# A change to a kernel

A Trainium2 kernel in raw Bass. Each change is traced through the code before it is run; then its result is given, and at the end why.

## The inputs

From the reference program:

~~~python
D_MODEL = 1024
BATCH = 1
SEQ = 256
DEPTH = 2
GRID_W = 64
CTX_LEN = 256
EPS = 1e-6
D_FF = 2816
LRU_WIDTH = 512
LRU_HEADS = 8
LRU_HEAD_DIM = LRU_WIDTH // LRU_HEADS
CONV_WIDTH = 4
CONV_LEFT = 2
RG_C = 8.0
MLP_GROUPS = 4
MLP_GROUP_DIM = 128
MLP_WIDTH = MLP_GROUPS * MLP_GROUP_DIM
CHUNK = 128
ROWS_PER_CHUNK = CHUNK // GRID_W
MIX_WIDTH = LRU_WIDTH + MLP_WIDTH
IN_PROJ_WIDTH = 2 * LRU_WIDTH + 2 * MLP_WIDTH
N_MOD = 9
kernel_name = "hybrid_rglru_chunkmlp_macaron_dit"
_drawn_inputs = setup_inputs
def setup_inputs(seed: int = 0) -> dict:
    key = jax.random.key(seed)
    ks = jax.random.split(key, 32)
    f32 = jnp.float32
    def nrm(k, shape, s):
        return jax.random.normal(k, shape, f32) * s
    def gain(k, shape):
        return 1.0 + 0.02 * jax.random.normal(k, shape, f32)
    u = jax.random.uniform(ks[20], (DEPTH, 2, LRU_WIDTH), f32, minval=0.9, maxval=0.999)
    a0 = u ** (1.0 / RG_C)
    lru_lambda = jnp.log(a0) - jnp.log1p(-a0)
    return {
        "x": nrm(ks[0], (BATCH, SEQ, D_MODEL), 1.0),
        "c": nrm(ks[1], (BATCH, D_MODEL), 1.0),
        "ctx": nrm(ks[2], (BATCH, CTX_LEN, D_MODEL), 1.0),
        "c_ctx": nrm(ks[3], (D_MODEL,), 1.0),
        "w_ada": nrm(ks[4], (DEPTH, D_MODEL, N_MOD * D_MODEL), 0.5 * D_MODEL ** -0.5),
        "b_ada": nrm(ks[5], (DEPTH, N_MOD * D_MODEL), 0.02),
        "ffn1_norm_g": gain(ks[6], (DEPTH, D_MODEL)),
        "ffn1_w_in": nrm(ks[7], (DEPTH, D_MODEL, 2 * D_FF), D_MODEL ** -0.5),
        "ffn1_w_out": nrm(ks[8], (DEPTH, D_FF, D_MODEL), D_FF ** -0.5),
        "mix_norm_g": gain(ks[9], (DEPTH, D_MODEL)),
        "w_in_mix": nrm(ks[10], (DEPTH, D_MODEL, IN_PROJ_WIDTH), D_MODEL ** -0.5),
        "lru_conv_w": nrm(ks[11], (DEPTH, CONV_WIDTH, LRU_WIDTH), CONV_WIDTH ** -0.5),
        "lru_conv_b": nrm(ks[12], (DEPTH, LRU_WIDTH), 0.02),
        "lru_w_r": nrm(ks[13], (DEPTH, 2, LRU_HEADS, LRU_HEAD_DIM, LRU_HEAD_DIM), LRU_HEAD_DIM ** -0.5),
        "lru_b_r": nrm(ks[14], (DEPTH, 2, LRU_WIDTH), 0.02),
        "lru_w_i": nrm(ks[15], (DEPTH, 2, LRU_HEADS, LRU_HEAD_DIM, LRU_HEAD_DIM), LRU_HEAD_DIM ** -0.5),
        "lru_b_i": nrm(ks[16], (DEPTH, 2, LRU_WIDTH), 0.02),
        "lru_lambda": lru_lambda,
        "sgu_norm_g": gain(ks[17], (DEPTH, MLP_WIDTH)),
        "sgu_w": nrm(ks[18], (DEPTH, MLP_GROUPS, CHUNK, CHUNK), CHUNK ** -0.5),
        "sgu_b": nrm(ks[19], (DEPTH, MLP_GROUPS, CHUNK), 0.02),
        "w_out_mix": nrm(ks[21], (DEPTH, MIX_WIDTH, D_MODEL), MIX_WIDTH ** -0.5),
        "ffn2_norm_g": gain(ks[22], (DEPTH, D_MODEL)),
        "ffn2_w_in": nrm(ks[23], (DEPTH, D_MODEL, 2 * D_FF), D_MODEL ** -0.5),
        "ffn2_w_out": nrm(ks[24], (DEPTH, D_FF, D_MODEL), D_FF ** -0.5),
        "final_norm_g": gain(ks[25], (D_MODEL,)),
    }
def setup_inputs(seed=0):
    import zlib
    import numpy as np
    out = dict(_drawn_inputs(seed))
    spreads = {}
    factors = {'ffn1_norm_g': 8.0,
     'mix_norm_g': 3.915,
     'lru_b_r': 37.353,
     'lru_b_i': 32.555,
     'sgu_norm_g': 8.0,
     'sgu_b': 8.0,
     'ffn2_norm_g': 8.0,
     'final_norm_g': 7.949,
     'lru_conv_b': 3.174}
    for name, (base, spread) in spreads.items():
        noise = np.random.default_rng([zlib.crc32(name.encode()), seed]).standard_normal(out[name].shape)
        drawn = base * np.exp(spread * noise) if base else spread * noise
        out[name] = __import__('jax').numpy.asarray(drawn.astype(out[name].dtype))
    for name, factor in factors.items():
        out[name] = (out[name] * factor).astype(out[name].dtype)
    return out
~~~

## The kernel

This version passes the check below. Parts that the changes do not touch are left out, as marked.

~~~python
import math
from contextlib import ExitStack
import numpy as np
import concourse.bass as bass
from concourse import mybir
F32 = mybir.dt.float32
F32R = mybir.dt.float32r
ACT = mybir.ActivationFunctionType
ALU = mybir.AluOpType
AX_X = mybir.AxisListType.X
P = 128
D = 1024
KD = D // P
SEQ = 256
T = 512
DFF = 2816
KF = DFF // P
DEPTH = 2
LT = 4
# ... lines 20 to 39 left out
GATE_LAG = 3
# ... lines 41 to 94 left out
def build(nc, x_t, params, head_w, ada_w, weights, gate_w, sgu_w, sgu_b, out):
    with ExitStack() as ctx:
        def sb(name, shape, dt=F32, scope=ctx):
            return scope.enter_context(nc.sbuf_tensor(name, shape, dt))
        def sem(name):
            return ctx.enter_context(nc.semaphore(name))
        res = sb("res", [P, KD, T])
        with ExitStack() as down_scope:
            down_acc = [sb(f"down_acc{i}", [P, 2, D], F32, down_scope) for i in range(2)]
        with ExitStack() as end_scope:
            final = sb("final", [P, KD, SEQ], F32, end_scope)
        z_hi = sb("z_hi", [P, KD, T], F32R)
        z_lo = sb("z_lo", [P, KD, T], F32R)
# ... lines 108 to 111 left out
        def behind_slot(name, *tiles):
            sb(f"before_{name}", [P, SLOT + NARROW_AT])
            made = [sb(*tile) for tile in tiles]
            room = P - NARROW_AT - sum(-(-math.prod(shape[1:]) // 8) * 8 for _, shape in tiles)
# ... lines 116 to 121 left out
        lam_t, = behind_slot("w_hi3", ("lam_t", [P, 6, DEPTH * 2 * LT]))
        ada_sums, half_b = behind_slot("w_lo0", ("ada_sums", [P, 4, 2 * KD]), ("half_b", [P, 2, DEPTH * 2 * LT]))
# ... lines 124 to 131 left out
        scr = sb("scr", [P, 3, T])
# ... lines 133 to 136 left out
        with ExitStack() as head_scope:
            ada_head = sb("ada_head", [P, KD, KD * 2 * P], F32, head_scope)
            head_sq = sb("head_sq", [P, KD, T], F32, head_scope)
        with ExitStack() as up_scope:
            sb("up_h_hi", [P, KF - 4, T], F32, up_scope)
            up_acc = [sb("up_acc0", [P, 2, D], F32, up_scope)]
            sb("up_h_lo", [P, KF - 4, T], F32, up_scope)
            up_acc.append(sb("up_acc1", [P, 2, D], F32, up_scope))
        with ExitStack() as ffn_scope:
            h_hi = sb("h_hi", [P, KF, T], F32R, ffn_scope)
            h_lo = sb("h_lo", [P, KF, T], F32R, ffn_scope)
        with ExitStack() as y_scope:
            y_hi = sb("y_hi", [P, KD, T], F32R, y_scope)
            y_lo = sb("y_lo", [P, KD, T], F32R, y_scope)
        with ExitStack() as y_scope:
            sb("y_before", [P, 34 * T - 16], F32, y_scope)
            y_hi_alone = sb("y_hi_alone", [P, KD, SEQ], F32R, y_scope)
            y_lo_alone = sb("y_lo_alone", [P, KD, SEQ], F32R, y_scope)
        def over(name):
            with ExitStack() as scope:
                return sb(name, [P, SLOT], F32R, scope)
        ahead_hi, ahead_lo = [None] * 3, [None] * 3
        ahead_hi[1] = over("w_hi_row5")
        l_s = sb("l_s", [P, 4, T])
        ahead_lo[1] = over("w_lo_row5")
        l_q = sb("l_q", [P, 4, T])
        ahead_hi[2] = over("w_hi_row6")
        l_bx = sb("l_bx", [P, 4, T])
        ahead_lo[2] = over("w_lo_row6")
        l_a = sb("l_a", [P, 4, T])
        y_lru = sb("y_lru", [P, LT, T])
        gl = sb("gl", [P, LT, T])
        with ExitStack() as y_scope:
            ahead_hi[0] = sb("w_hi_row4", [P, SLOT], F32R, y_scope)
            ahead_lo[0] = sb("w_lo_row4", [P, SLOT], F32R, y_scope)
        v_n = sb("v_n", [P, 4, 512])
        with ExitStack() as gate_scope:
            xc_swapped = sb("xc_swapped", [P, LT, T], F32, gate_scope)
# ... lines 175 to 181 stand in the diff
        bank = [ctx.enter_context(nc.psum_tensor(f"bank{i}", [P, 512], F32)) for i in range(8)]
        pa, po, p_ada, p_misc = bank[0:4], bank[4:6], bank[6], bank[7]
        x_bank = pa[0:3] + po[1:2]
        def ss_bank(n, s):
            return ((po[0], pa[3]) if n == 0 else (p_misc, po[0]))[s]
        def spread_bank(n, s):
            return ((po[1], pa[3]) if n == 0 else (po[1], p_misc))[s]
        raw_in = [sem(f"raw_in{i}") for i in range(RING)]
        ada_in = [sem(f"ada_in{i}") for i in range(ADA_RING)]
        hi_ready, lo_ready, slot_done = sem("hi_ready"), sem("lo_ready"), sem("slot_done")
        acc_first, acc_done = sem("acc_first"), sem("acc_done")
        halves_folded, quarters_folded = sem("halves_folded"), sem("quarters_folded")
        turned, summed, mods_ready = sem("turned"), sem("summed"), sem("mods_ready")
        head_in = [sem(f"head_in{i}") for i in range(KD)]
        head_sum, head_mm, head_turned = sem("head_sum"), sem("head_mm"), sem("head_turned")
        x_in = [sem(f"x_in{i}") for i in range(X_PIECES)]
        par_in, out_done, mix_in, bd_in = sem("par_in"), sem("out_done"), sem("mix_in"), sem("bd_in")
        const_ready, cvec_ready = sem("const_ready"), sem("cvec_ready")
        prepped, pool_chain, dve_chain, act_chain = sem("prepped"), sem("pool_chain"), sem("dve_chain"), sem("act_chain")
        silu_ready, hid_ready = sem("silu_ready"), sem("hid_ready")
        hid_hi_ready, hid_lo_ready = sem("hid_hi_ready"), sem("hid_lo_ready")
        res_ready, sq_ready, sqsum_ready = sem("res_ready"), sem("sq_ready"), sem("sqsum_ready")
        lat_done, res_lat_ready, sq_lat_ready = sem("lat_done"), sem("res_lat_ready"), sem("sq_lat_ready")
        total_ready = sem("total_ready")
        ss_done, var_ready, rstd_ready = sem("ss_done"), sem("var_ready"), sem("rstd_ready")
        bcast_done = sem("bcast_done")
        gain_ready, base_gain_ready = sem("gain_ready"), sem("base_gain_ready")
        log_ready, inverse_ready, inverse_copied = sem("log_ready"), sem("inverse_ready"), sem("inverse_copied")
        final_ready, final_last_ready = sem("final_ready"), sem("final_last_ready")
        zt_ready, z_hi_ready, z_ready = sem("zt_ready"), sem("z_hi_ready"), sem("z_ready")
        copy_ready, xc_ready, gate_mm = sem("copy_ready"), sem("xc_ready"), sem("gate_mm")
        ti_ready, exp_ready = sem("ti_ready"), sem("exp_ready")
        sqrt_ready, scan_ready = sem("sqrt_ready"), sem("scan_ready")
        gelu_ready, vvar_ready, vrstd_ready = sem("gelu_ready"), sem("vvar_ready"), sem("vrstd_ready")
        vn_ready, spatial_mm, zz_ready = sem("vn_ready"), sem("spatial_mm"), sem("zz_ready")
        y_ready, y_hi_ready, y_lo_ready = sem("y_ready"), sem("y_hi_ready"), sem("y_lo_ready")
        lam_ready, pad_zero = sem("lam_ready"), sem("pad_zero")
        swapped = [sem(f"swapped{t}") for t in range(LT)]
        block = ctx.enter_context(nc.Block())
        COLS = (slice(0, SEQ), slice(SEQ, T))
        LATENT, CONTEXT, BOTH = (COLS[0], COLS[0]), (COLS[1], COLS[1]), (slice(0, T), slice(0, T))
        ALONE = (COLS[0], slice(LAT0, LAT0 + SEQ))
        def all_of(n_streams):
            return BOTH if n_streams == 2 else ALONE
        def y_of(l):
            return (y_hi_alone, y_lo_alone, COLS[0]) if l == DEPTH - 1 else (y_hi, y_lo, slice(0, T))
        def y_count(l, k):
            return KD * l + Y_ORDER[l].index(k) + 1
        def row_cols(n, s):
            return COLS[s] if streams(dft(n)) == 2 else ALONE[1]
        HID0 = 2
        MODS0 = 1
        HID_LO0 = 1
        def dft(n):
# ... lines 236 to 241 stand in the diff
            return slice(HEAD * a, HEAD * a + HEAD)
        def halves(n):
            return sum(streams(dft(i)) for i in range(n))
        def ring_piece(at, t):
            m, k = divmod(t - at["first"], KD)
            return (at["mod"] + m, k) if 0 <= m < at["mods"] else None
        def turn_of(at, t):
            for m in range(at["mods"]):
                if t == min(at["first"] + KD * m + TURN_LAG, TURN_BY[DOWN_SLOTS if at["first"] == 0 else UP_SLOTS]):
                    return at["mod"] + m
            return None
        def acc_count(mod, k, st):
            return mod * 2 * (KD - 1) + (k - 1) * 2 + st + 1
        def quarter(g):
            first = (g % 2) * D + (g // 2) * 512
            return slice(first, first + 512)
        def acc_of(at, mod):
            return (down_acc if at["first"] == 0 else up_acc)[(mod - at["mod"]) % 2]
        def pieces(n):
            both = range(streams(dft(n)))
            return [(k, s) for k in range(KD) for s in both] if n == 0 else [(k, s) for s in both for k in range(KD)]
        def z_piece(n, k, s):
            return KD * halves(n) + pieces(n).index((k, s)) + 1
        def split_rows(n):
            return () if n == 0 or streams(dft(n)) == 1 else (6, 7) if n % 3 == 2 else (7,)
        def split_before(n):
            return sum(len(split_rows(i)) for i in range(n))
        def pool_sums(n):
            return sum(6 if len(split_rows(i)) == 1 else 5 for i in range(1, n + 1))
        def tail_bank(d, s, n):
            if n % 3 == 2 and d < 2:
                return (p_ada, p_misc)[d]
            if n == 3 * DEPTH - 1 and d in (4, 5):
                return pa[d - 4]
            return po[d % 2] if s == 0 or d not in split_rows(n) else pa[3] if d == KD - 1 else p_ada
        @block.sync
        def _(sp):
# ... lines 279 to 303 left out
            def swap_dma(l, q):
                if q < LT:
                    sp.wait_ge(xc_ready, LT * l + q + 1)
                    for a in range(2):
                        sp.dma_start(xc_swapped[head_rows(a), q, :], xc[head_rows(1 - a), q, :]).then_inc(swapped[q], 16)
# ... lines 309 to 367 left out
        def _(pe):
# ... lines 369 to 415 left out
            def spread_sums(dst, src, start, stop):
                return pe.matmul(dst[:, 0:SEQ], ones[:, 0:1].to_broadcast([P, P]), scr[:, src, 0:SEQ],
# ... lines 418 to 439 left out
            def first_slots(n, base, banks):
# ... lines 441 to 467 left out
                def row(k, s, slots):
                    c = columns_of(base + slots[0], k)
                    z = row_cols(n, s)
                    last = k == KD - 1 and s == both
# ... lines 472 to 480 left out
                    for q in slots:
                        m = pe.matmul(banks[q][:, COLS[s]], w_hi[:, q, c], z_lo[:, k, z], start=False,
                                      stop=last, skip_group_check=True)
                        if last:
# ... lines 485 to 578 left out
            def in_stage(l):
                at = AT[l, "in"]
                n = 3 * l + 1
                wl = SEQ if l == DEPTH - 1 else T
                sets = 2 if wl == SEQ else 1
                pe.wait_ge(hid_ready, HID0 + KF * (2 * l + 1))
                first_slots(n, at["slot"], x_bank[0:SIDE])
                for q in range(SIDE, IN_SLOTS):
# ... lines 587 to 603 left out
                    else:
                        dst = {0: x_bank, 2: (po * 2), 3: pa}[kind][t]
                        part = BOTH if kind == 0 or wl == T else LATENT
# ... lines 607 to 609 left out
                    if GATE_LAG <= q < GATE_LAG + 8:
                        u = q - GATE_LAG
# ... lines 612 to 618 left out
                        if u >= sets:
                            pe.wait_ge(ti_ready, 8 * l + u - sets + 1)
                        pe.wait_ge(swapped[t_], 32 * (l + 1))
                        for kind_, dst in enumerate(gate_banks(l, u)):
                            for a in range(2):
                                rows = head_rows(a ^ kind_)
                                m = pe.matmul(dst[head_rows(a), :], bd[rows, kind_ * 8 + d_ * 4 + t_, :], (xc, xc_swapped)[kind_][rows, t_, :],
                                              start=True, stop=True, tile_position=(HEAD * (a ^ kind_), HEAD * a), skip_group_check=True)
                        m.then_inc(gate_mm, 1)
                    for g in {12: (0, 1), 13: (2,), 14: (3,)}.get(q, ()):
                        if g < 2:
                            pe.wait_ge(ti_ready, 8 * (l + 1))
# ... lines 631 to 637 left out
            def out_stage(l):
                at = AT[l, "out"]
                n = 3 * l + 2
                ss = range(streams(SEQ if l == DEPTH - 1 else T))
# ... lines 642 to 646 left out
                def begin(d):
# ... lines 648 to 650 left out
                    elif l == DEPTH - 1 and d in (4, 5):
                        pe.wait_ge(y_ready, y_count(l, d))
                    elif l == DEPTH - 1:
# ... lines 654 to 709 left out
            throwaway(WARM_UP, p_ada, T)
# ... lines 711 to 713 left out
            throwaway(WARM_UP, p_ada, T)
# ... lines 715 to 729 left out
        def _(act):
# ... lines 731 to 756 left out
            def by_gain(d):
                g = C_GAIN + 3 * DEPTH * KD + d
                act.activation(res[:, d, 0:SEQ], res[:, d, 0:SEQ], ACT.Copy, scale=par[:, g:g + 1]).then_inc(gain_ready, 1)
            def root(n):
                act.wait_ge(ss_done, halves(n) + 1)
                act.activation(logarithm, ss_bank(n, 0)[:, 0:SEQ], ACT.Ln, bias=eps, scale=1.0 / D).then_inc(log_ready, 1)
                act.wait_ge(log_ready, n - 3 * DEPTH + 2)
                act.activation(spread_bank(n, 0)[:, 0:SEQ], logarithm, ACT.Exp, scale=-0.5).then_inc(inverse_ready, 1)
            def norm(n, base):
                if n == 3 * DEPTH:
                    root(n)
                    act.activation(inverse, logarithm, ACT.Exp, scale=-0.5).then_inc(inverse_copied, 1)
                    return
                def z_high(k, s):
                    act.wait_ge(zt_ready, z_piece(n, k, s))
                    act.activation(z_hi[:, k, row_cols(n, s)], scr[:, k % 3, COLS[s]], ACT.Identity,
                                   bias=n_shift[:, n, k, s:s + 1]).then_inc(z_hi_ready, 1)
                if not split_rows(n):
                    for k, s in pieces(n):
# ... lines 776 to 778 left out
                        if n == 0 and s == 1:
                            for q in {0: (1,), 1: (2,), 6: (3,)}.get(k, ()):
                                split_hi(q, q)
                        if n == 0 and s == 1 and k == 4:
                            act.wait_ge(lam_ready, 1)
                            act.activation(lam_t[:, 1, :], lam_t[:, 0, :], ACT.Exp, scale=-1.0).then_inc(lam_ready, 1)
# ... lines 785 to 810 left out
            def ring_acts(at, t):
                row = ring_piece(at, t)
                if row is not None and row[1] == 0:
# ... lines 814 to 817 left out
                    for st in range(2):
                        act.activation(acc_of(at, mod)[:, st, :], ada_raw[:, 0, :], ACT.Copy,
                                       scale=c_two[:, 0, st:st + 1]).then_inc(acc_first, 1)
# ... lines 821 to 853 left out
                    if n == 3 * DEPTH and q == 5:
                        load_log_and_exp()
                    if q % 3 == 2 and n == 3 * DEPTH:
                        act.wait_ge(sq_ready, KD * n + q // 3 + 1)
                        by_gain(q // 3)
                    ring_acts(at, q)
                norm(n, at["slot"] + DOWN_SLOTS)
            def weight_ahead(slot, i):
                act.wait_ge(raw_in[i], 16 * (slot // RING + 1))
                if i > 0:
                    act.wait_ge(scan_ready, 4 * (DEPTH - 1) + 3)
                act.activation(ahead_hi[i][:], raw[:, i, :], ACT.Copy).then_inc(hi_ready, 1)
            def in_stage(l):
                at = AT[l, "in"]
                wl = SEQ if l == DEPTH - 1 else T
                ns = wl // SEQ
                for q in range(IN_SLOTS):
                    act.wait_ge(slot_done, at["slot"] + q + 1)
                    kind, t = q // 4, q % 4
                    if kind == 0:
                        c = C_CONV + l * 5 * LT + t
                        act.activation(xc[:, t, :], x_bank[t][:], ACT.Identity, bias=par[:, c + 4 * LT:c + 4 * LT + 1],
                                       scale=par[:, c + 2 * LT:c + 2 * LT + 1])
                        if t >= 2:
                            act.wait_ge(xc_ready, 4 * l + t - 1)
                        act.activation(xpad[:, t % 2, :, 2:2 + SEQ], x_bank[t].rearrange("p (s n) -> p s n", s=2),
                                       ACT.Copy).then_inc(copy_ready, 1)
                    if kind == 2:
                        act.activation(gl[:, t, 0:wl], po[t % 2][:, 0:wl], ACT.Copy).then_inc(copy_ready, 1)
                    split_hi(at["slot"] + q + 4, q % 4)
                    if q == 2:
                        act.activation(warm[:], ones[:, 0:1], ACT.Exp)
                    if q == 9:
                        act.wait_ge(vrstd_ready, l + 1)
                        for m_ in range(wl // P):
# ... lines 889 to 916 stand in the diff
                            act.activation(gl[:, t_, 0:wl], gl[:, t_, 0:wl], ACT.Gelu_apprx_tanh).then_inc(gelu_ready, 1)
                    if q == 13 and l < DEPTH - 1:
                        act.wait_ge(scan_ready, 4 * (l + 1))
                    rows = {13: (0, 1, 2), 15: (4, 5, 6, 7, 3)} if l == DEPTH - 1 else {13: range(4), 14: (4, 5), 15: (6, 7)}
                    for k in rows.get(q, ()):
                        if l == DEPTH - 1 and k == 3:
                            act.wait_ge(spatial_mm, 4 * (l + 1))
                            for i in range(3):
                                weight_ahead(AT[l, "out"]["slot"] + 4 + i, i)
                        act.wait_ge(y_ready, y_count(l, k))
                        src = y_lru if k < 4 else y_sgu
                        high, _, cols = y_of(l)
                        act.activation(high[:, k, cols], src[:, k % 4, 0:wl], ACT.Copy).then_inc(y_hi_ready, 1)
            def out_stage(l):
                at = AT[l, "out"]
                n = 3 * l + 2
                if l == DEPTH - 1:
                    after = at["slot"] + OUT_SLOTS
                    load_log_and_exp()
                    act.wait_ge(slot_done, at["slot"] + 4)
                    square(0, n)
                    square(1, n)
                    split_hi(at["slot"] + 7, 3)
                    square(2, n)
                    square(3, n)
                    split_hi(after, 0)
                    square(4, n)
                    square(5, n)
                    split_hi(after + 1, 1)
                    square(6, n)
                    square(7, n)
                    root(n)
                    split_hi(after + 2, 2)
                    act.wait_ge(slot_done, after)
                    norm(n, after)
# ... lines 952 to 981 left out
        def _(dve):
            chain = [0]
            def link(ins):
                chain[0] += 1
                ins.then_inc(dve_chain, 1)
                dve.wait_ge(dve_chain, chain[0])
# ... lines 988 to 992 left out
            def ada_turn(at, mod):
# ... lines 994 to 1001 left out
                dve.tensor_reduce(ada_sums[:, mod % 4, :], ada_turned[:], AX_X, ALU.add).then_inc(summed, 1)
            def residual(n, d, s, ready):
                if d == 0 and s == 0:
                    dve.wait_ge(prepped, 2 * n - 1)
                m = dve.scalar_tensor_tensor(res[:, d, COLS[s]], tail_bank(d, s, n)[:, COLS[s]], gates[:, n - 1, d, s:s + 1],
                                             res[:, d, COLS[s]], ALU.mult, ALU.add)
                if ready is not None:
                    m.then_inc(ready, 1)
            def add_square(n, d):
# ... lines 1011 to 1014 left out
                dve.tensor_tensor(scr[:, 2, 0:w], scr[:, 2, 0:w], scr[:, d % 2, 0:w], ALU.add).then_inc(sqsum_ready, 1)
# ... lines 1016 to 1020 left out
            def norm(n, base):
                w = dft(n)
                if n == 0:
                    first = SUMS_DIRECT
                    for d in range(first + 1, KD):
# ... lines 1026 to 1028 left out
                        dve.tensor_tensor(scr[:, 2, :], head_sq[:, first, :] if d == first + 1 else scr[:, 2, :], head_sq[:, d, :],
                                          ALU.add).then_inc(head_sum, 1)
                def variance(s):
                    dve.wait_ge(ss_done, halves(n) + s + 1)
                    dve.tensor_scalar(tok[:, 2 * s:2 * s + 2], ss_bank(n, s)[:, 0:2], 1.0 / D, EPS,
                                      ALU.mult, ALU.add).then_inc(var_ready, 1)
                def total(s):
                    rows = split_rows(n)
                    dve.wait_ge(sqsum_ready, pool_sums(n))
                    for i, d in enumerate(rows):
                        dve.wait_ge(sq_ready if s else sq_lat_ready, KD * n + d + 1 if s else split_before(n) + i + 1)
                        m = dve.tensor_tensor(scr[:, 2, COLS[s]], scr[:, 2, COLS[s]], scr[:, d % 2, COLS[s]], ALU.add)
                        if d == rows[-1]:
                            m.then_inc(total_ready, 1)
                        else:
                            link(m)
# ... lines 1045 to 1057 left out
                elif split_rows(n):
# ... lines 1059 to 1061 left out
                if n == 3 * DEPTH:
                    dve.wait_ge(inverse_ready, 2)
                    for rows in OUT_PIECES:
                        dve.wait_ge(gain_ready, rows.stop)
                        dve.tensor_tensor(final[:, rows, :], res[:, rows, 0:w],
                                          spread_bank(n, 0)[:, 0:w].unsqueeze(1).to_broadcast([P, rows.stop - rows.start, w]),
                                          ALU.mult).then_inc(final_ready, 1)
                    return
                def scaled(k, s):
# ... lines 1071 to 1077 left out
                    dve.scalar_tensor_tensor(scr[:, k % 3, COLS[s]], res[:, k, COLS[s]], n_gain[:, n, k, s:s + 1],
                                             bank[:, COLS[s]], ALU.mult, ALU.mult).then_inc(zt_ready, 1)
                def z_low(k, s):
                    dve.wait_ge(z_hi_ready, z_piece(n, k, s))
                    dve.scalar_tensor_tensor(z_lo[:, k, row_cols(n, s)], scr[:, k % 3, COLS[s]], n_shift[:, n, k, s:s + 1],
                                             z_hi[:, k, row_cols(n, s)].bitcast(F32), ALU.add, ALU.subtract).then_inc(z_ready, 1)
                def head_turn(b):
# ... lines 1085 to 1090 left out
                    dve.tensor_tensor(n_shift[:, 0, b, :], ada_turned[:, 0, 0:2], par[:, C_BADA + b:C_BADA + b + 1].to_broadcast([P, 2]),
                                      ALU.add)
                    m = dve.scalar_tensor_tensor(n_gain[:, 0, b, :], ada_turned[:, 1, 0:2], par[:, C_GAIN + b:C_GAIN + b + 1],
                                                 base_gain[:, b:b + 1].to_broadcast([P, 2]), ALU.mult, ALU.add)
# ... lines 1095 to 1097 left out
                    else:
                        link(m)
# ... lines 1100 to 1133 left out
            def ring_adds(at, t):
# ... lines 1135 to 1141 left out
                for st in range(2):
# ... lines 1143 to 1146 left out
                    dve.scalar_tensor_tensor(acc[:, st, :], ada_raw[:, u % ADA_RING, :], c_two[:, k, st:st + 1],
                                             acc[:, st, :], ALU.mult, ALU.add).then_inc(acc_done, 1)
# ... lines 1149 to 1152 left out
            def up_stage(l, f):
                at = AT[l, "up", f]
                w = dft(3 * l + 2 * f)
                def slot(i, p):
# ... lines 1157 to 1159 left out
                    if q % 2 == 1:
# ... lines 1161 to 1164 left out
                        dve.tensor_tensor(scr[:, 2, 0:w], scr[:, q // 2, 0:w], pa[q][:, 0:w], ALU.mult).then_inc(hid_ready, 1)
                    split_lo(s + 4, q)
                    if q % 2 == 1:
                        dve.wait_ge(hid_hi_ready, j + 1)
                        hid = slice(jj, jj + 1) if isinstance(jj, int) else bass.ds(jj, 1)
                        dve.tensor_tensor(h_lo[:, hid, all_of(streams(w))[1]].rearrange("p a n -> p (a n)"), scr[:, 2, 0:w],
                                          h_hi[:, hid, all_of(streams(w))[1]].rearrange("p a n -> p (a n)").bitcast(F32),
                                          ALU.subtract).then_inc(hid_lo_ready, 1)
                for t in range(UP_SLOTS):
                    ring_turn(at, t)
                    ring_adds(at, t)
                    slot(t // 4, t % 4)
                    if at["slot"] + t == 0:
                        softplus()
            def down_stage(l, f):
                at = AT[l, "down", f]
                n = 3 * l + 2 * f + 1
                for q in range(DOWN_SLOTS - (3 if split_rows(n) else 0)):
                    ring_turn(at, q)
                    ring_adds(at, q)
                    dve.wait_ge(slot_done, at["slot"] + q + 1)
                    if q % 3 == 2:
                        residual_row(n, q // 3)
                    if q < DOWN_SLOTS - 1:
                        split_lo(at["slot"] + q + 4, q % 4)
                norm(n, at["slot"] + DOWN_SLOTS)
            def conv(l, t):
                dve.wait_ge(copy_ready, 8 * l + t + 1)
                if t == 0:
                    dve.wait_ge(pad_zero, l + 1)
                o = xc[:, t, :].rearrange("p (s n) -> p s n", s=2)
                c = C_CONV + l * 5 * LT + t
                for k in (0, 1, 3):
                    m = dve.scalar_tensor_tensor(o, xpad[:, t % 2, :, k:k + SEQ], par[:, c + k * LT:c + k * LT + 1], o,
                                                 ALU.mult, ALU.add)
                    if k < 3:
# ... lines 1201 to 1229 stand in the diff
                src = (p_ada, p_misc, po[0], po[1])[g][:, 0:wl].rearrange("p (m j) -> p m j", j=P)
                o = y_sgu[:, g, 0:wl].rearrange("p (m j) -> p m j", j=P)
                c = C_SGU + l * LT + g
                if g == 0:
                    dve.wait_ge(mix_in, 32 * (l + 1))
                dve.scalar_tensor_tensor(o, src, par[:, c:c + 1], bs[:, g, :].unsqueeze(1).to_broadcast([P, m4, P]),
                                         ALU.mult, ALU.add).then_inc(zz_ready, 1)
            def y_full(l, k, wl):
                if k < 4:
                    dve.wait_ge(gelu_ready, 4 * l + k + 1)
                    dve.wait_ge(scan_ready, 4 * l + k + 1)
                    y, factor = y_lru, gl[:, k, 0:wl]
                else:
                    dve.wait_ge(zz_ready, 4 * l + k - 3)
                    y, factor = y_sgu, pa[k - 4][:, 0:wl]
                dve.tensor_tensor(y[:, k % 4, 0:wl], y[:, k % 4, 0:wl], factor, ALU.mult).then_inc(y_ready, 1)
            def y_low(l, k, wl):
                src = y_lru if k < 4 else y_sgu
                high, low, cols = y_of(l)
                dve.wait_ge(y_hi_ready, y_count(l, k))
                dve.tensor_tensor(low[:, k, cols], src[:, k % 4, 0:wl], high[:, k, cols].bitcast(F32),
                                  ALU.subtract).then_inc(y_lo_ready, 1)
            def weight_ahead(slot, i):
                dve.wait_ge(hi_ready, slot + 1)
                dve.tensor_tensor(ahead_lo[i][:], raw[:, i, :], ahead_hi[i][:].bitcast(F32), ALU.subtract).then_inc(lo_ready, 1)
            def tail(l, wl):
                base = AT[l, "in"]["slot"]
                def out_lo(i):
                    dve.wait_ge(slot_done, base + 13 + i)
                    split_lo(base + 16 + i, i)
                if l < DEPTH - 1:
                    out_lo(0)
                    scans(l, 3)
                    for k in range(4):
                        y_full(l, k, wl)
# ... lines 1265 to 1274 left out
                    y_low(l, 5, wl)
                    spatial_gate(l, 3, wl)
                    y_full(l, 6, wl)
                    dve.wait_ge(slot_done, base + 16)
                    y_full(l, 7, wl)
                    y_low(l, 6, wl)
                    y_low(l, 7, wl)
                    out_lo(3)
                    return
                out_lo(0)
                for k in range(3):
                    y_full(l, k, wl)
                out_lo(1)
                for k in range(3):
                    y_low(l, k, wl)
                y_full(l, 4, wl)
                spatial_gate(l, 2, wl)
                y_full(l, 5, wl)
                spatial_gate(l, 3, wl)
                y_low(l, 4, wl)
                y_low(l, 5, wl)
                y_full(l, 6, wl)
                dve.wait_ge(slot_done, base + 16)
                y_full(l, 7, wl)
                y_low(l, 6, wl)
                y_low(l, 7, wl)
                out_lo(2)
                out_lo(3)
                weight_ahead(base + 20, 0)
                weight_ahead(base + 21, 1)
                scans(l, 3)
                y_full(l, 3, wl)
                y_low(l, 3, wl)
                weight_ahead(base + 22, 2)
            def in_stage(l):
# ... lines 1310 to 1324 stand in the diff
                    if q == 7:
                        for m_ in range(m4):
                            m = dve.bn_stats(bn6[:, m_, :], pa[m_][:])
                        link(m)
# ... lines 1329 to 1334 stand in the diff
                scans(l, 2)
                tail(l, wl)
            def out_stage(l):
                at = AT[l, "out"]
                n = 3 * l + 2
                if l == DEPTH - 1:
                    after = at["slot"] + OUT_SLOTS
                    def output_row(d):
                        dve.wait_ge(slot_done, at["slot"] + d + 1)
                        residual_row(n, d)
                    for d in range(6):
                        output_row(d)
                    add_square(n, 1)
                    split_lo(at["slot"] + 7, 3)
                    add_square(n, 2)
                    add_square(n, 3)
                    output_row(6)
                    split_lo(after, 0)
                    add_square(n, 4)
                    add_square(n, 5)
                    output_row(7)
                    split_lo(after + 1, 1)
                    norm(n, after)
                    return
                for q in range(OUT_SLOTS - len(split_rows(n))):
                    dve.wait_ge(slot_done, at["slot"] + q + 1)
                    residual_row(n, q)
                    if q < OUT_SLOTS - 1:
                        split_lo(at["slot"] + q + 4, q % 4)
                norm(n, at["slot"] + OUT_SLOTS)
            lam = par[:, C_LAM:C_LAM + DEPTH * 2 * LT]
            def lam_abs():
                dve.wait_ge(par_in, 16)
                link(dve.tensor_scalar(lam_t[:, 0, :], lam, -1.0, None, ALU.mult))
                dve.tensor_tensor(lam_t[:, 0, :], lam_t[:, 0, :], lam, ALU.max).then_inc(lam_ready, 1)
            def softplus():
                dve.wait_ge(lam_ready, 2)
                link(dve.tensor_scalar(lam_t[:, 2, :], lam_t[:, 1, :], 2.0, None, ALU.add))
                link(dve.reciprocal(lam_t[:, 2, :], lam_t[:, 2, :]))
                link(dve.tensor_tensor(lam_t[:, 1, :], lam_t[:, 1, :], lam_t[:, 2, :], ALU.mult))
                link(dve.tensor_tensor(lam_t[:, 2, :], lam_t[:, 1, :], lam_t[:, 1, :], ALU.mult))
                link(dve.tensor_scalar(lam_t[:, 3, :], lam_t[:, 2, :], 1.0 / 17, None, ALU.mult))
                for c in range(15, 1, -2):
                    link(dve.scalar_tensor_tensor(lam_t[:, 3, :], lam_t[:, 3, :], 1.0 / c, lam_t[:, 2, :], ALU.add, ALU.mult))
                link(dve.scalar_tensor_tensor(lam_t[:, 3, :], lam_t[:, 3, :], 1.0, lam_t[:, 1, :], ALU.add, ALU.mult))
                link(dve.tensor_scalar(lam_t[:, 0, :], lam, -1.0, 0.0, ALU.mult, ALU.max))
                link(dve.scalar_tensor_tensor(lam_t[:, 3, :], lam_t[:, 3, :], 2.0, lam_t[:, 0, :], ALU.mult, ALU.add))
                dve.tensor_scalar(lam_t[:, 4, :], lam_t[:, 3, :], 2.0, None, ALU.mult)
                dve.tensor_scalar(lam_t[:, 5, :], lam_t[:, 3, :], -4.0, None, ALU.mult)
                dve.tensor_scalar(half_b[:, 0, :], par[:, C_BR:C_BR + DEPTH * 2 * LT], 0.5, None, ALU.mult)
                dve.tensor_scalar(half_b[:, 1, :], par[:, C_BI:C_BI + DEPTH * 2 * LT], 0.5, None, ALU.mult).then_inc(lam_ready, 1)
# ... lines 1386 to 1398 left out
        def _(pool):
            chain = [0]
            def link(ins):
                chain[0] += 1
                ins.then_inc(pool_chain, 1)
                pool.wait_ge(pool_chain, chain[0])
# ... lines 1405 to 1407 left out
            def prep_norm(l, i):
# ... lines 1409 to 1412 left out
                pool.tensor_tensor(n_shift[:, n, :, :], mods[:, a:a + KD, :], bias_of(l, 3 * i), ALU.add)
                link(pool.tensor_tensor(n_gain[:, n, :, :], mods[:, b:b + KD, :], bias_of(l, 3 * i + 1), ALU.add))
                link(pool.tensor_scalar(n_gain[:, n, :, :], n_gain[:, n, :, :], 1.0, None, ALU.add))
                g = C_GAIN + n * KD
                pool.tensor_tensor(n_gain[:, n, :, :], n_gain[:, n, :, :],
                                   par[:, g:g + KD].unsqueeze(2).to_broadcast([P, KD, 2]), ALU.mult).then_inc(prepped, 1)
            def prep_gate(l, i):
# ... lines 1420 to 1423 left out
                link(pool.tensor_tensor(gates[:, n, :, :], mods[:, a:a + KD, :], bias_of(l, 3 * i + 2), ALU.add))
                pool.tensor_scalar(gates[:, n, :, :], gates[:, n, :, :], 1.0 if i == 1 else 0.5, None,
                                   ALU.mult).then_inc(prepped, 1)
            def fold(at, mod):
# ... lines 1428 to 1430 left out
                pool.dma_start(acc[low, :, 0:512], acc[high, :, 0:512], accum_op=ALU.add).then_inc(halves_folded, 16)
                pool.dma_start(acc[high, :, 512:D], acc[low, :, 512:D], accum_op=ALU.add).then_inc(halves_folded, 16)
                pool.wait_ge(halves_folded, 32 * (mod + 1))
                acc = acc.rearrange("p s n -> p (s n)")
                for g in range(4):
                    own, other = slice(32 * g, 32 * g + 32), slice(32 * (g ^ 1), 32 * (g ^ 1) + 32)
                    pool.dma_start(acc[own, quarter(g)], acc[other, quarter(g)], accum_op=ALU.add).then_inc(quarters_folded, 16)
            def norm(n):
                w = dft(n)
                down = AT[(n - 1) // 3, "down", (n - 1) % 3 // 2] if n % 3 != 2 and n else None
                for d in range(1, 1 + pool_sums(n) - pool_sums(n - 1) if n not in (0, 3 * DEPTH - 1) else 1):
# ... lines 1442 to 1444 left out
                    pool.tensor_tensor(scr[:, 2, 0:w], scr[:, 2, 0:w], scr[:, d % 2, 0:w], ALU.add).then_inc(sqsum_ready, 1)
                    if down is not None and d in FOLD_AT[:down["mods"]]:
                        fold(down, down["mod"] + FOLD_AT.index(d))
                if n == 3 * DEPTH:
                    pool.wait_ge(gain_ready, OUT_LAST.stop)
                    pool.wait_ge(inverse_copied, 1)
                    pool.tensor_tensor(final[:, OUT_LAST, :], res[:, OUT_LAST, 0:w],
                                       inverse.unsqueeze(1).to_broadcast([P, OUT_LAST.stop - OUT_LAST.start, w]),
                                       ALU.mult).then_inc(final_last_ready, 1)
# ... lines 1454 to 1462 left out
            def in_stage(l):
                m4 = (SEQ if l == DEPTH - 1 else T) // P
                pool.wait_ge(vvar_ready, l + 1)
                link(pool.tensor_scalar(tok[:, 0:m4], bn2[:, 0:m4, 1], EPS, None, ALU.add))
                link(pool.tensor_tensor(tokr[:, 0:m4], tok[:, 0:m4], mhalf[:, 0:m4], ALU.pow))
                link(pool.tensor_tensor(tok[:, 0:m4], bn2[:, 0:m4, 0], tokr[:, 0:m4], ALU.mult))
                pool.tensor_scalar(tok[:, 0:m4], tok[:, 0:m4], -1.0, None, ALU.mult).then_inc(vrstd_ready, 1)
            def zero_pads(l):
                pool.wait_ge(slot_done, AT[l, "in"]["slot"])
                pool.memset(xpad[:, :, :, 0:2], 0.0)
                pool.memset(xpad[:, :, :, 2 + SEQ:3 + SEQ], 0.0).then_inc(pad_zero, 1)
# ... lines 1474 to 1476 left out
            link(pool.memset(ident[:], 0.0))
# ... lines 1478 to 1480 left out
            link(pool.tensor_scalar(base_gain[:], par[:, C_BADA + KD:C_BADA + 2 * KD], 1.0, None, ALU.add))
            pool.tensor_tensor(base_gain[:], base_gain[:], par[:, C_GAIN:C_GAIN + KD], ALU.mult).then_inc(base_gain_ready, 1)
# ... lines 1483 to 1521 left out
def _columns(a):
    a = np.asarray(a)
    return a.reshape(-1, P).T
def kernel(**inputs):
# ... lines 1526 to 1528 left out
    x_t = np.concatenate([t["x"][0], t["ctx"][0]], axis=0).T.reshape(KD, P, T).transpose(1, 0, 2)
# ... lines 1530 to 1550 left out
    out = nc.dram_tensor("out", (P, KD, SEQ), F32, kind="ExternalOutput").ap()
    build(nc, *args, out)
    got = run_bass_kernel_spmd(nc, [arrays], core_ids=[0]).results[0]["out"]
    return got.transpose(2, 1, 0).reshape(1, SEQ, D)
~~~

## The check

Each version is built for the chip and then run in the instruction-level simulator with its race detector on. The run must end, and the outputs must be finite and agree with the reference within bounds. A version can fail by a data race, a semaphore race, a deadlock, NaN or inf, wrong values, a read of memory that it has not written, or a refusal by the build. The simulator fills memory that was never written with NaN and refuses most reads of bytes that still belong to an earlier tile.

## Change 1, to the kernel above

~~~diff
--- before.py
+++ after.py
@@ -175,7 +175,7 @@
         y_sgu = sb("y_sgu", [P, LT, T])
         xpad = sb("xpad", [P, 2, 2, SEQ + 3])
         xc = sb("xc", [P, LT, T])
-        sb("y_alone_rest", [P, 16, P])
+        fifth = sb("fifth", [P, 4, T])
         ws = sb("ws", [P, LT, P])
         bs = sb("bs", [P, LT, P])
         inverse, logarithm = scr[:, 0, SEQ:T], scr[:, 1, SEQ:T]
@@ -236,6 +236,10 @@
             return SEQ if n >= 5 else T
         def gate_banks(l, u):
             return pa[2:4] if l == DEPTH - 1 and u % 2 else [p_ada, p_misc]
+        def unit_tiles(l, u):
+            if l == DEPTH - 1 and u == 4:
+                return tuple(fifth[:, i, :] for i in range(4))
+            return tuple(tile[:, u % 4, :] for tile in (l_q, l_bx, l_a, l_s))
         def streams(width):
             return 1 if width == SEQ else 2
         def head_rows(a):
@@ -889,28 +893,29 @@
                             m = act.activation(v_n[:, m_, :], pa[m_][:], ACT.Identity, bias=tok[:, m_:m_ + 1],
                                                scale=tokr[:, m_:m_ + 1])
                         m.then_inc(vn_ready, 1)
-                    late = GATE_LAG + (l == DEPTH - 1)
-                    for u in [u_ for u_ in range(8) if q == u_ + (GATE_LAG if u_ < 4 else late)]:
+                    last = l == DEPTH - 1
+                    for u in [u_ for u_ in range(8) if q == u_ + GATE_LAG + (last and u_ > 4)]:
                         t_, d_ = u // 2, u % 2
                         c = l * 8 + d_ * 4 + t_
-                        r = u % 4
+                        u_q, u_bx, u_a, u_s = unit_tiles(l, u)
                         g_r, g_i = gate_banks(l, u)
                         act.wait_ge(gate_mm, 8 * l + u + 1)
-                        if u >= 4:
+                        if u == 0:
+                            act.wait_ge(lam_ready, 3)
+                        elif u >= 4 + last:
                             act.wait_ge(scan_ready, 4 * l + t_ - 1)
-                        elif u == 0:
-                            act.wait_ge(lam_ready, 3)
-                        act.activation(l_q[:, r, :], g_r[:], ACT.Tanh, bias=half_b[:, 0, c:c + 1], scale=0.5).then_inc(act_chain, 1)
-                        act.activation(l_bx[:, r, :], g_i[:], ACT.Tanh, bias=half_b[:, 1, c:c + 1], scale=0.5).then_inc(ti_ready, 1)
+                        act.activation(u_q, g_r[:], ACT.Tanh, bias=half_b[:, 0, c:c + 1], scale=0.5).then_inc(act_chain, 1)
+                        act.activation(u_bx, g_i[:], ACT.Tanh, bias=half_b[:, 1, c:c + 1], scale=0.5).then_inc(ti_ready, 1)
                         act.wait_ge(act_chain, 2 * (8 * l + u) + 1)
-                        act.activation(l_a[:, r, :], l_q[:, r, :], ACT.Exp, bias=lam_t[:, 5, c:c + 1],
+                        act.activation(u_a, u_q, ACT.Exp, bias=lam_t[:, 5, c:c + 1],
                                        scale=lam_t[:, 5, c:c + 1]).then_inc(exp_ready, 1)
-                        act.activation(l_s[:, r, :], l_q[:, r, :], ACT.Tanh, bias=lam_t[:, 4, c:c + 1],
+                        act.activation(u_s, u_q, ACT.Tanh, bias=lam_t[:, 4, c:c + 1],
                                        scale=lam_t[:, 4, c:c + 1]).then_inc(act_chain, 1)
-                        if u % 4 == 3:
-                            for u_ in range(u - 3, u + 1):
+                        if u in ((4, 7) if last else (3, 7)):
+                            for u_ in range(u // 5 * 4, u // 5 * 4 + 4):
+                                root_of = unit_tiles(l, u_)[3]
                                 act.wait_ge(act_chain, 2 * (8 * l + u_) + 2)
-                                act.activation(l_s[:, u_ % 4, :], l_s[:, u_ % 4, :], ACT.Sqrt).then_inc(sqrt_ready, 1)
+                                act.activation(root_of, root_of, ACT.Sqrt).then_inc(sqrt_ready, 1)
                     if q == 12:
                         for t_ in range(LT):
                             act.wait_ge(copy_ready, 8 * (l + 1))
@@ -1201,29 +1206,28 @@
                         link(m)
                 m.then_inc(xc_ready, 1)
             def coefficients(l, u):
-                r = u % 4
+                u_q, u_bx, u_a, _ = unit_tiles(l, u)
                 dve.wait_ge(ti_ready, 8 * l + u + 1)
-                link(dve.scalar_tensor_tensor(l_bx[:, r, :], l_bx[:, r, :], 1.0, xc[:, u // 2, :], ALU.add, ALU.mult))
+                link(dve.scalar_tensor_tensor(u_bx, u_bx, 1.0, xc[:, u // 2, :], ALU.add, ALU.mult))
                 dve.wait_ge(exp_ready, 8 * l + u + 1)
                 dve.wait_ge(act_chain, 2 * (8 * l + u) + 2)
-                link(dve.scalar_tensor_tensor(l_q[:, r, :], l_a[:, r, :], 1.0, l_bx[:, r, :], ALU.add, ALU.mult))
+                link(dve.scalar_tensor_tensor(u_q, u_a, 1.0, u_bx, ALU.add, ALU.mult))
             def scans(l, t):
                 for d in range(2):
                     u = 2 * t + d
-                    r = u % 4
+                    u_q, u_bx, u_a, u_s = unit_tiles(l, u)
                     dve.wait_ge(sqrt_ready, 8 * l + u + 1)
-                    link(dve.scalar_tensor_tensor(l_q[:, r, :], l_q[:, r, :], 0.5, l_s[:, r, :], ALU.mult, ALU.mult))
+                    link(dve.scalar_tensor_tensor(u_q, u_q, 0.5, u_s, ALU.mult, ALU.mult))
                     if d == 0:
-                        link(dve.tensor_tensor_scan(l_bx[:, r, SEQ:T], l_a[:, r, SEQ:T], l_q[:, r, SEQ:T], 0.0,
+                        link(dve.tensor_tensor_scan(u_bx[:, SEQ:T], u_a[:, SEQ:T], u_q[:, SEQ:T], 0.0,
                                                     ALU.mult, ALU.add))
-                        dve.tensor_tensor_scan(l_bx[:, r, 0:SEQ], l_a[:, r, 0:SEQ], l_q[:, r, 0:SEQ],
-                                               l_bx[:, r, T - 1:T], ALU.mult, ALU.add)
+                        dve.tensor_tensor_scan(u_bx[:, 0:SEQ], u_a[:, 0:SEQ], u_q[:, 0:SEQ],
+                                               u_bx[:, T - 1:T], ALU.mult, ALU.add)
                     else:
-                        link(dve.tensor_tensor_scan(l_bx[:, r, ::-1], l_a[:, r, ::-1], l_q[:, r, ::-1], 0.0,
+                        link(dve.tensor_tensor_scan(u_bx[:, ::-1], u_a[:, ::-1], u_q[:, ::-1], 0.0,
                                                     ALU.mult, ALU.add))
-                r0 = (2 * t) % 4
                 wl = SEQ if l == DEPTH - 1 else T
-                dve.tensor_tensor(y_lru[:, t, 0:wl], l_bx[:, r0, 0:wl], l_bx[:, r0 + 1, 0:wl], ALU.add).then_inc(scan_ready, 1)
+                dve.tensor_tensor(y_lru[:, t, 0:wl], unit_tiles(l, 2 * t)[1][:, 0:wl], unit_tiles(l, 2 * t + 1)[1][:, 0:wl], ALU.add).then_inc(scan_ready, 1)
             def spatial_gate(l, g, wl):
                 m4 = wl // P
                 dve.wait_ge(spatial_mm, 4 * l + g + 1)
@@ -1310,15 +1314,19 @@
                 at = AT[l, "in"]
                 wl = SEQ if l == DEPTH - 1 else T
                 m4 = wl // P
+                last = l == DEPTH - 1
+                units = {3: (0,), 4: (1,), 5: (2,), 6: (3,), 9: (4, 5), 10: (6,), 11: (7,)}
+                if last:
+                    units.update({7: (4,), 9: (5,)})
                 for q in range(12):
                     s = at["slot"] + q + 4
-                    if q in (7, 8):
+                    if q == 8 or q == 7 and not last:
                         scans(l, q - 7)
                     dve.wait_ge(slot_done, at["slot"] + q + 1)
                     if q < 3:
                         conv(l, q)
                     split_lo(s, q % 4)
-                    for u in {3: (0,), 4: (1,), 5: (2,), 6: (3,), 9: (4, 5), 10: (6,), 11: (7,)}.get(q, ()):
+                    for u in units.get(q, ()) if not (last and q == 7) else ():
                         coefficients(l, u)
                     if q == 3:
                         conv(l, q)
@@ -1329,6 +1337,9 @@
                         for m_ in range(m4):
                             m = dve.bn_aggr(bn2[:, m_, :], bn6[:, m_, :])
                         m.then_inc(vvar_ready, 1)
+                    if q == 7 and last:
+                        coefficients(l, 4)
+                        scans(l, 0)
                 if l == DEPTH - 1:
                     spatial_gate(l, 0, wl)
                     spatial_gate(l, 1, wl)
~~~

### Trace

1. Hunks in order.
 - Allocation: `y_alone_rest` [P,16,P] becomes `fifth` [P,4,T].
 - New helper `unit_tiles`: last-layer unit 4 maps to `fifth`, every other unit to row `u % 4` of `l_q, l_bx, l_a, l_s`.
 - ScalarE `in_stage`: last-layer unit 4 moves from q=8 to q=7 and loses its `scan_ready` wait; the square roots of units 0..3 move after unit 4. Touches `act_chain`, `ti_ready`, `exp_ready`, `sqrt_ready`.
 - VectorE `coefficients` and `scans`: operands renamed through `unit_tiles`.
 - VectorE `in_stage`: in the last layer, `coefficients(l, 4)` and `scans(l, 0)` come after the q=7 statistics; unit 5 stays at q=9.

2. Space. The old tile is 16·128·4 = 8192 bytes and the new one 4·512·4 = 8192 bytes, so `ws` and `bs` keep their places.

3. What shares those bytes? Offsets are in floats from the base where `h_hi` and `l_s` both start: `l_s` 0, `l_q` 2048, `l_bx` 4096, `l_a` 6144, `y_lru` 8192, `gl` 10240, `v_n` 12288, `xc_swapped` and `y_sgu` 14336, `xpad` 16384. `xpad` has 2·2·259 = 1036 floats, 1040 if rounded to 32 bytes. Then `xc` is 17424..19472 and `fifth` 19472..21520. `y_before` has 34·512−16 = 17392 floats, so `y_hi_alone` is 17392..19440 and `y_lo_alone` 19440..21488. `fifth` therefore lies under `y_lo_alone`, under `h_lo` (11264..22528), and partly under `up_acc1` (20480..22528). `y_hi_alone` ends short of it.

4. Can ScalarE write `fifth` while `h_lo` or `up_acc1` is live? The first write follows `act.wait_ge(gate_mm, 8 * l + u + 1)`, which is 13 for l=1, u=4. That matmul is issued after the FFN1 down matmuls that read `h_lo`. The Trainium skill's TensorE page states that matmuls start and complete in program order, so those reads are over. `up_acc1` shares bytes with `h_lo` rows 18..21, which FFN1 itself writes and the down stage reads, so its use precedes that as well. The fold and turn lines are partly left out; the printed reuse by `h_lo` already places them earlier.

5. Can `y_low` overwrite `fifth` while unit 4 is needed? Unit 4 is last read in `scans(l, 2)`, whose closing add reads `unit_tiles(l, 4)[1]` and increments `scan_ready` to 4+3 = 7. In the last-layer `tail`, `y_full` for k=0..2 comes before the first `y_low`; k=2 waits `scan_ready >= 4 * l + k + 1 = 7`. So the add has completed, not merely issued, before `y_low(l, 0)` writes. ScalarE's last touch, the root in `fifth[:, 3, :]`, is covered by `dve.wait_ge(sqrt_ready, 13)` in `scans`. The overlay is ordered.

6. ScalarE unit schedule with `last` true: `u_ + 3 + (last and u_ > 4)` gives u=0..4 at q=3..7 and u=5,6,7 at q=9,10,11. For l=0 it gives 3..10, as the removed `late = GATE_LAG` did. Every unit occurs once, in ascending order, so `act_chain` reaches 2(8l+u)+1 and +2 as the waits assume.

7. The removed wait. Unit 4 formerly took row 0 and needed scan 0 finished. It now writes only `fifth`, so unit 0's row stays intact. Unit 5 uses row 1 and waits `scan_ready >= 4·1+2−1 = 5`, which is scan 0, the last reader of unit 1. Units 6 and 7 wait for 6, which is scan 1, the last reader of rows 2 and 3. For l=0, `u >= 4 + last` is still `u >= 4`. The `lam_ready` wait remains for u=0.

8. Square roots. In the last layer u=4 gives `4 // 5 * 4 = 0`, so units 0..3; u=7 gives 4, so units 4..7. At l=0, u=3 and u=7 give the same two ranges. `sqrt_ready` reaches 8l+4 and then 8l+8 in unit order. Each root waits for its own `act_chain` value, and `unit_tiles(l, 4)[3]` names the bytes that unit 4's last Tanh wrote. Counts agree with the `8 * l + u + 1` wait in `scans`.

9. Does a cycle appear at q=7? VectorE waits `slot_done`, does `split_lo`, then the statistics with `vvar_ready`, then `coefficients(l, 4)`, which waits `ti_ready` 13, `exp_ready` 13 and `act_chain` 26. ScalarE at q=7 does `split_hi`, then unit 4 after `gate_mm` 13, with no wait for a scan. PE's unit 4 sits at q=7 and needs `ti_ready` 8+4−2+1 = 11, unit 2, given at ScalarE q=5, and `swapped[2]`, fed by the convolutions at VectorE q<3. ScalarE then runs roots 0..3, freeing `scans(l, 0)`. At q=9 it waits `vrstd_ready`, whose source `vvar_ready` precedes the moved block, and then scan 0 for unit 5. VectorE runs `scans(l, 1)` at q=8 on roots already made. No link points backward.

10. Gate banks. Unit 4 uses `p_ada, p_misc`, last held by unit 2; PE waits for unit 2's `ti_ready`, whose Tanh follows the other bank's Tanh on the strict-FIFO ScalarE queue. PE fills them for spatial g=0,1 only after `ti_ready` 16. Earlier ScalarE reading does not disturb this.

11. VectorE lists. Last layer: `units` holds 3:(0), 4:(1), 5:(2), 6:(3), 7:(4), 9:(5), 10:(6), 11:(7); the general loop skips q=7 and the later block runs unit 4, so it runs once. Scans run 0 at q=7, 1 at q=8, then 2, and 3 in `tail`. At l=0 the q=7 and q=8 scans remain before the slot wait. Does `coefficients` overwrite `u_q` too early? It waits `act_chain` 2(8l+u)+2, after both ScalarE reads. Is `xc[:, 2, :]` still present? `y_hi_alone` covers it only after `y_ready` in `tail`.

12. Same-engine ordering in `scans`. The VectorE page warns that its DRAIN does not make a read after write safe. The multiply and the first scan are linked, and the unlinked second half is followed by unit 5's linked instructions before the add, so completion is enforced. The final add uses tiles of units 2t and 2t+1; for t=2 that is `fifth[:, 1, :]` and row 1 of `l_bx`.

13. Weights ahead. `ahead_hi[1]` and its fellows lie over the starts of `l_s, l_q, l_bx, l_a` and are filled after `scan_ready` 7. Units 6 and 7 keep rows 2 and 3, so the pending scan 3 is placed as earlier, and unit 4 no longer occupies row 0 at all. `SLOT` is left out, but no demand on it grew.

14. Operands. All are fp32 SBUF views starting at partition 0. Slicing twice, as `u_bx[:, ::-1]` on `fifth[:, i, :]` or `l_bx[:, r, :]`, describes the same addresses as the one-step slice; other printed code also slices views again (`acc[own, quarter(g)]`).

15. Forecast. The riskiest new access is unit 4's use of bytes shared with `h_lo` before and `y_lo_alone` after; `gate_mm` 13 closes the first and the `scan_ready` 7 wait in `y_full(l, 2, wl)` closes the second. Counts, rows and waits agree, so a pass is expected; the remaining doubt lies in the left-out lines.

Verdict before the run: it passes the check (chance of passing: 91 in 100).

### Result

The version passed the check. It also gave the right result on a Trainium2 chip.

## Why change 1 passed

A near version failed with a data race:

~~~text
RaceCondition: Single-core race (core 0)
READ(l_q) without proper synchronization with prior op WRITE(w_lo_row5) which is DVE instruction #1132, but this READ is only synchronized with DVE instructions through #1126.
Prior Instruction I-13983 : DVE TensorTensor wait:S[hi_ready]>=250 out=[dt.float32r@w_lo_row5_set:[[1024, 128], [1, 1024]]] in=[dt.float32@raw_set+1024:[[4096, 128], [1, 1024]], dt.float32@w_hi_row5_set:[[1024, 128], [1, 1024]]] op=AluOpType.subtract  update:S[lo_ready]++1
[cut]
~~~

From that version to this one:

~~~diff
--- before.py
+++ after.py
@@ -240,6 +240,5 @@
             if l == DEPTH - 1 and u == 4:
                 return tuple(fifth[:, i, :] for i in range(4))
-            r = u - 5 if l == DEPTH - 1 and u > 4 else u % 4
-            return tuple(tile[:, r, :] for tile in (l_q, l_bx, l_a, l_s))
+            return tuple(tile[:, u % 4, :] for tile in (l_q, l_bx, l_a, l_s))
         def streams(width):
             return 1 if width == SEQ else 2
@@ -904,7 +903,5 @@
                         if u == 0:
                             act.wait_ge(lam_ready, 3)
-                        elif last and u >= 5:
-                            act.wait_ge(scan_ready, 4 * l + u // 7 + 1)
-                        elif u >= 4 and not last:
+                        elif u >= 4 + last:
                             act.wait_ge(scan_ready, 4 * l + t_ - 1)
                         act.activation(u_q, g_r[:], ACT.Tanh, bias=half_b[:, 0, c:c + 1], scale=0.5).then_inc(act_chain, 1)
~~~

The easiest place to break is which rows are still live when the next weights are laid over `l_s, l_q, l_bx, l_a`. In the last layer's `tail`, `weight_ahead(base + 21, 1)` comes before `scans(l, 3)`. It writes `w_lo_row5`, which starts where `l_q` starts. The message gives its width as 1024 floats, so it covers rows 0 and 1 of 512 each.

`tile[:, u % 4, :]` leaves units 6 and 7 in rows 2 and 3, clear of that write. Unit 4 sits in `fifth`, and unit 5 (row 1) is finished by scan 2, before the overlay.

The near version used `r = u - 5`, which put unit 6 in row 1 and unit 7 in row 2. The weight write then fell on unit 6's row of `l_q` before scan 3. The printed write is that subtract on VectorE. The reader is cut off; it is likely the first multiply in `scans(l, 3)`. A wait between that write and the read would not help, because the row would hold weights. `ahead_hi[1]` and `ahead_hi[2]`, released at `scan_ready` 7, would likewise cover row 1 of `l_s` and `l_bx`.

The rule comes from the code's layout and issue order; the message supplies the width. The near version on a chip: not run.

The trace in hindsight. The forecast was right. Step 13 decided it: "Units 6 and 7 keep rows 2 and 3" is the very property the near version lost. That step rested on the left-out `SLOT`; the message supplies 1024, two rows. Step 15 ranked the `fifth` overlay as riskiest, while the near version failed on the row mapping. Recounted: `fifth` 19472..21520, `gate_mm` 13, `ti_ready` 11, `scan_ready` 5, 6 and 7 all stand. Step 3's list of sharers is incomplete: `head_sq` (16384..20480) also overlaps `fifth`, and the printed lines use it only in `norm` for `n == 0`, long before the last layer. Step 4 leaned partly on left-out fold and turn lines; the pass and the right chip result show no failure there.

To carry over. When a change remaps which row a work unit uses in a buffer that later data overlays, list the units still unread when each overlay write is issued, and check their rows against the overlay's width, same-engine writes included.
